# A change to a kernel

A Trainium2 kernel in raw Bass. Each change is traced through the code before it is run; then its result is given, and at the end why.

## The inputs

From the reference program:

~~~python
D_MODEL = 1024
BATCH = 1
SEQ = 256
DEPTH = 2
N_MIXERS = 2
N_RET = (DEPTH + 1) // 2
N_LRU = DEPTH // 2
RET_HEADS = D_MODEL // 256
RET_DK = 256
RET_DV = 2 * RET_DK
RET_QK_W = RET_HEADS * RET_DK
RET_V_W = RET_HEADS * RET_DV
RET_CHUNK = 128
ROPE_BASE = 10000.0
LRU_WIDTH = 1536
LRU_BLOCK = 256
LRU_BLOCKS = LRU_WIDTH // LRU_BLOCK
LRU_CONV = 4
LRU_C = 8.0
D_FF = ((8 * D_MODEL // 3 + 255) // 256) * 256
NORM_EPS = 1e-6
DEPTH_2 = 1
GRID_W = 64
CTX_LEN = 256
D_SSD = D_MODEL
SSD_HEADDIM = 64
SSD_HEADS = D_SSD // SSD_HEADDIM
SSD_GROUPS = 4
SSD_HEADS_PER_GROUP = SSD_HEADS // SSD_GROUPS
SSD_STATE = 128
CONV_W = 5
CHUNK = 128
CONV_DIM = D_SSD + 2 * SSD_GROUPS * SSD_STATE
D_FOURIER = D_MODEL // 2
FOURIER_GROUPS = 4
FOURIER_CH = D_FOURIER // FOURIER_GROUPS
D_MIX = D_SSD + D_FOURIER
D_PROJ = D_SSD + CONV_DIM + 2 * SSD_HEADS + D_FOURIER
N_EXPERT_GROUPS = 4
EXPERTS_PER_GROUP = 8
N_EXPERTS = N_EXPERT_GROUPS * EXPERTS_PER_GROUP
TOP_K_INNER = 2
def setup_inputs(seed=0):
    out = dict(first_inputs(seed))
    for name, value in second_inputs(seed + 1).items():
        if name != "x":
            out[name + "_2"] = value
    return out
def setup_inputs(seed=0):
    import zlib
    import numpy as np
    out = dict(_drawn_inputs(seed))
    spreads = {}
    factors = {'lru_gate_b': 14.461,
     'ctx_2': 4.232,
     'norm1_2': 2.885,
     'conv_b_2': 8.0,
     'd_skip_2': 200.0,
     'ssd_norm_2': 3.546,
     'b_rg_2': 21.957,
     'b_re_2': 18.345,
     'norm2_2': 3.251}
    for name, (base, spread) in spreads.items():
        noise = np.random.default_rng([zlib.crc32(name.encode()), seed]).standard_normal(out[name].shape)
        drawn = base * np.exp(spread * noise) if base else spread * noise
        out[name] = jnp.asarray(drawn.astype(out[name].dtype))
    for name, factor in factors.items():
        out[name] = (out[name] * factor).astype(out[name].dtype)
    return out
~~~

## The kernel

This version passes the check below. Parts that the changes do not touch are left out, as marked.

~~~python
from contextlib import ExitStack
import numpy as np
import concourse.bass as bass
from concourse import mybir
F32 = mybir.dt.float32
F32R = mybir.dt.float32r
I32 = mybir.dt.int32
ALU = mybir.AluOpType
ACT = mybir.ActivationFunctionType
AX_X = mybir.AxisListType.X
P = 128
T = 256
D = 1024
KD = D // P
EPS = 1e-6
HEADS, DK, DV = 4, 256, 512
KV = HEADS * DV // P
LW = 1536
KL = LW // P
LCONV = 4
LPAD = LCONV - 1
FF = 2816
KF = FF // P
SH, SP_, SG_, SN = 16, 64, 4, 128
KX, KB = D // P, SG_ * SN // P
CONV = 5
CPAD = CONV // 2
ND = 2 * SH
FG = 4
NG, NJ, FE = 4, 8, 512
NE = NG * NJ
KE = FE // P
CAP = 64
UNIT = 4096
BPU = UNIT // P
BPC = 8
CHUNK = BPC * P
SPLIT = 3
RING = 6
ROT = 6
# ... lines 41 to 46 left out
for _name, _w in _VEC:
# ... lines 48 to 50 left out
STREAM = [("ret_g", 0, 4), ("ret_v", 0, 4), ("ret_q", 0, 2), ("ret_k", 0, 2), ("mod", 0, 1), ("ret_out", 0, 4),
# ... lines 52 to 54 left out
          ("ssd_f", 0, 1), ("mix_out", 0, 3)]
UNIT_AT, _n = {}, 0
for _name, _first, _count in STREAM:
    for _i in range(_count):
# ... lines 59 to 67 stand in the diff
              for _i in range(_c)]
EXPERT_UNITS = 3 * NE
BODY = 12
TILE, _seq = {}, []
# ... lines 72 to 81 left out
_tiles("ffn_in0", 2 * KF // 2)
_tiles("ffn_out0", 4)
_tiles("lru_u", KL // 2)
_tiles("lru_y", KL // 2)
_tiles("lru_gate", KL)
_tiles("lru_out", 4)
_tiles("ffn_in1", 2 * KF // 2)
_tiles("ffn_out1", 4)
# ... lines 90 to 99 left out
_tiles("ssd_z", 4)
_tiles("ssd_f", 2)
# ... lines 102 to 123 left out
    TILE[_item] = _n
def two_blocks(nc, a, out):
    ctx = ExitStack()
    with ctx:
# ... lines 128 to 131 left out
        def over(of, off, name, *dims):
            return nc.alloc_sbuf_tensor_at(name, [P, *dims], F32R, offset=base[of] + 4 * off)
        def sem(name):
            return ctx.enter_context(nc.semaphore(name))
        ps = ctx.enter_context(nc.psum_tensor("ps", [P, 8, 512], F32))
        base = {}
        ring = [sb(f"ring{s}", [P, UNIT]) for s in range(RING)]
# ... lines 139 to 144 left out
        cst = sb("cst", [P, 2560])
        lnb = sb("lnb", [P, T])
        rstd = sb("rstd", [P, T])
        mod = sb("mod", [P, 6 * KD, 2])
        coef = sb("coef", [P, 3, KD])
        csil = sb("csil", [P, KD, 2])
        act2 = sb("act2", [P, 2, 512])
# ... lines 152 to 154 left out
        wdt = sb("wdt", [P, KD, ND])
        HM = sb("HM", [P, 2 * KD, T])
        SQ = sb("SQ", [P, KD, T])
        work = sb("work", [P, 13888])
        H, M = HM[:, 0:KD, :], HM[:, KD:2 * KD, :]
        flat_hm = HM[:, :, :].rearrange("p a b -> p (a b)")
# ... lines 161 to 168 left out
        def at(off, *dims, of=None):
            return cut((work if of is None else of)[:, off:off + int(np.prod(dims))], *dims)
        def col(name, i=0, n=1, rows=P):
            return vec[0:rows, VOFF[name][0] + i:VOFF[name][0] + i + n]
        q, k, v, sg = at(0, HEADS * 2, T), at(2048, HEADS * 2, T), at(4096, 2, HEADS * DV), at(8192, KV, T)
        rope_tmp = at(2048, 2, 512, of=flat_hm)
        sT = at(3072, 2, 384, of=flat_hm)
        on = at(0, 4, 512, of=flat_sq)
        ost = at(0, 8, 6, of=small)
        omv = at(48, 8, 2, of=small)
        osd, ors = small[:, 64:72], small[:, 72:80]
        rcos, rsin = cst[:, 0:512], cst[:, 512:1024]
# ... lines 181 to 196 stand in the diff
        sp8, nsp8 = small[:, 96:96 + KL], small[:, 108:108 + KL]
        lsp = at(120, 3, KL, of=small)
# ... lines 199 to 204 stand in the diff
        ctxT = at(1560, KD, T)
        xs_lat, b_lat, c_lat = at(1560, KX, T), at(3608, KB, T), at(4632, KB, T)
        xs_tok, b_tok = at(5656, 4, D), at(9752, 2, KB * P)
        mix = at(10776, KX + FG, T)
# ... lines 209 to 234 left out
        slot_full = [sem(f"slot_full{i}") for i in range(RING)]
        slot_used = [sem(f"slot_used{i}") for i in range(RING)]
        bank_full = [sem(f"bank_full{i}") for i in range(ROT)]
        bank_read = [sem(f"bank_read{i}") for i in range(ROT)]
# ... lines 239 to 245 stand in the diff
            "m_ready", "even_head", "y_ready", "exp_arg", "exp_ready", "msk_ready", "route_ready", "moe_init",
            "eq_ready", "sel_ready", "gath_full", "xg_ready", "sc_full", "sc_free", "gu_full", "gs_ready",
            "hs_ready", "ht_full", "ht_ready", "y_full", "yp_ready", "out_done", "dve_step", "act_step")}
        def bank(t):
            return ps[:, t % ROT, :]
# ... lines 251 to 253 left out
        def await_full(eng, t):
            eng.wait_ge(bank_full[t % ROT], t // ROT + 1)
# ... lines 256 to 267 stand in the diff
                 ("h", 6), ("h", 7), ("h", 8)]
        def await_norm(eng, n):
            kind, i = NORMS[n]
            eng.wait_ge(s["h_ready"] if kind == "h" else s["x_ready"], (KD if kind == "h" else 4) * (i + 1))
        block = ctx.enter_context(nc.Block())
        @block.sync
        def _(sp):
# ... lines 275 to 296 stand in the diff
        @block.gpsimd
        def _(pool):
            pool.dma_start(cst[:, :], a["ret_cst"]).then_inc(s["ld_ret"], 16)
            pool.dma_start(iota[:, :], a["glob"][:, 0:CAP]).then_inc(s["ld_glob"], 16)
            pool.dma_start(ident[:, :], a["glob"][:, CAP:CAP + P]).then_inc(s["ld_glob"], 16)
# ... lines 302 to 309 stand in the diff
            pool.dma_start(wroute, a["wroute"]).then_inc(s["ld_route"], 16)
        @block.tensor
        def _(pe):
# ... lines 313 to 322 stand in the diff
                    assert inc is None
                    i.then_inc(left.pop(), 1)
                elif inc is not None:
                    i.then_inc(inc, 1)
            def gemm(name, tile, mtiles, ktiles, src, ready=None, cols=T, per=2, first_block=0, first_tile=0):
                for m in range(mtiles):
                    t = TILE[tile, first_tile + m // per]
                    if m % per == 0:
                        await_room(pe, t)
                    for c in range(ktiles):
                        b = first_block + m * ktiles + c
                        if b % BPU == 0:
                            gemm.w = weights(name, b // BPU)
                        if m == 0 and ready is not None:
                            ready(c)
                        last = c == ktiles - 1 and (m % per == per - 1 or m == mtiles - 1)
                        mm(bank(t)[:, (m % per) * cols:(m % per + 1) * cols], gemm.w[:, (b % BPU) * P:(b % BPU + 1) * P],
# ... lines 340 to 352 stand in the diff
                        if b % BPC == 0:
                            pe.wait_ge(s["w_lo_ready"], n + 1)
                            if n:
                                left.append(s["chunk_used"])
# ... lines 357 to 367 stand in the diff
                    pe.wait_ge(s["csil_ready"], 1)
                for m in range(4):
# ... lines 370 to 379 left out
            def squares_of_input(i):
                return lambda j: pe.wait_ge(s["sq_ready"], 4 * i + j + 1)
            def squares_of_tiles(name):
                return lambda j: await_read(pe, TILE[name, j])
            def turned(t, srcs, last=True):
                for n, src in enumerate(srcs):
                    i = pe.transpose(bank(t)[:, n * P:(n + 1) * P], src, ident[:, :])
                i.then_inc(bank_full[t % ROT], 1)
            pe.wait_ge(s["ones_set"], 1)
            norm_sums(squares_of_input(0))
            split_gemm("ret_g", KV, KD, in_hi, in_lo, input_split(0), tile="g")
            for h in range(HEADS):
# ... lines 392 to 394 left out
                for c in range(KD):
# ... lines 396 to 398 left out
                    if c % 2 == 0:
                        pe.wait_ge(s["w_lo_ready"], n + 1)
                        left.append(s["chunk_used"])
                    wh, wl = (w[:, c % 2 * 512:(c % 2 + 1) * 512] for w in (part_hi(n), part_lo(n)))
                    for tau in range(2):
                        xh, xl = (x[:, c, tau * P:(tau + 1) * P] for x in (in_hi, in_lo))
# ... lines 405 to 412 stand in the diff
                pe.wait_ge(s["rope_done"], 4 + h + 1)
                for c in range(2):
                    mm(bank(t)[:, 0:T], k[:, 2 * h + c, 0:P], q[:, 2 * h + c, :], c == 0, c == 1)
# ... lines 416 to 451 left out
            norm_sums(squares_of_tiles("ffn_out0"))
# ... lines 453 to 471 left out
            gemm("lru_out", "lru_out", KD, KL, lambda c: li[:, c, :], lambda c: pe.wait_ge(s["go_ready"], c // 4 + 1))
# ... lines 473 to 477 left out
            norm_sums(squares_of_tiles("ffn_out1"))
# ... lines 479 to 482 left out
            def turn(m):
# ... lines 484 to 486 left out
                blocks = [wctx[:, m % 2, 0:P], wctx[:, m % 2, P:T]]
# ... lines 488 to 513 stand in the diff
            for n, src in enumerate((a_lat[:, 0:P], a_lat[:, P:T], dtx[:, T:T + P], dtx[:, T + P:2 * T],
                                     dtx[:, 0:P], dtx[:, P:T])):
                i = pe.transpose(bank(t)[:, n * ND:(n + 1) * ND], src, ident[0:ND, 0:ND])
            i.then_inc(bank_full[t % ROT], 1)
            pe.wait_ge(s["xw_ready"], 4)
            await_read(pe, TILE["turn", KX + KB - 1])
            await_read(pe, TILE["turn", KX + KB - 2])
# ... lines 521 to 528 left out
            pe.wait_ge(s["wt_ready"], KX + 2 * KB)
            for kind, i in head_order():
# ... lines 531 to 543 left out
                else:
# ... lines 545 to 553 left out
                    dm, par = decm[:, i % 2], i % 2
                    state_of = h0[:, i // 4, :]
                    lo = (i % 4) * SP_
# ... lines 557 to 563 left out
            def fourier(g):
                t = TILE["dft", 3 * g]
                await_room(pe, t)
                if g == 0:
                    await_read(pe, TILE["ssd_f", 1])
# ... lines 569 to 574 left out
                for n, (tau, part, tab) in enumerate(((0, 0, clx), (1, 0, clx), (0, 1, slx), (1, 1, slx))):
                    lo = tau * 256 + part * P
# ... lines 577 to 580 left out
                mm(bank(t + 2)[:, 0:T], wfour[:, g, :], spec[:, g % 2, :], True, True, bank_full[(t + 2) % ROT])
            fourier(0)
            norm_sums(squares_of_input(6))
            for g in range(1, FG):
# ... lines 585 to 590 stand in the diff
            t = TILE["route", 0]
            for tau in range(2):
                for half in range(2):
                    tt = TILE["t_tok", 2 * tau + half]
# ... lines 595 to 614 left out
            def scatter(use0, n0, par):
                for part in range(4):
                    pe.wait_ge(s["sc_free"], use0 + (n0 + max(part, 1) + 1))
# ... lines 618 to 622 left out
            def gather(par, count):
                pe.wait_ge(s["sel_ready"], count)
# ... lines 625 to 631 left out
            with pe.Fori(0, n_rounds) as r:
                with pe.Fori(0, EXPERT_UNITS // BODY) as b:
                    turns = r * (EXPERT_UNITS // BODY) + b
# ... lines 635 to 644 stand in the diff
                                pe.wait_ge(s["yp_ready"], pair + 1)
                                scatter(turns * 10, 5 * par, 1 - par)
# ... lines 647 to 652 left out
                        pe.wait_ge(s["sc_free"], turns * 10 + (5 * par + 5))
# ... lines 654 to 664 left out
                        for c in range(KE):
                            for half in range(2):
                                for e in range(2):
                                    lo = c * D + half * 512
# ... lines 669 to 675 left out
        def _(act):
            steps = [0]
            def fn(o, i, f, inc=None, **kw):
                x = act.activation(o, i, f, **kw)
                if inc is not None:
                    x.then_inc(inc, 1)
                return x
# ... lines 683 to 686 left out
            def read(t, o, f=ACT.Copy, cols=512, **kw):
                await_full(act, t)
# ... lines 689 to 691 left out
            def squares(src, ready):
                for j in range(4):
                    ready(j)
                    fn(pairs(SQ, j), pairs(src, j), ACT.Square, s["sq_ready"])
            def inv_rms(n):
                act.wait_ge(s["stats_full"], n + 1)
                if n and n != 9:
# ... lines 699 to 704 stand in the diff
                    fn(dst(c), dst(c), ACT.Identity, s["h_ready"], scale=gain(c), bias=shift(c))
            def mixer_out(name, before=None):
                for j in range(4):
# ... lines 708 to 710 left out
                    await_full(act, t)
                    fn(pairs(M, j), bank(t), ACT.Copy)
                    fn(pairs(SQ, j), bank(t), ACT.Square, bank_read[t % ROT])
            def x_after(i):
                return lambda j: act.wait_ge(s["x_ready"], 4 * i + j + 1)
            chunk = [0]
# ... lines 717 to 726 stand in the diff
                    act.wait_ge(s["h_ready"], KD * i + c + 1)
                    fn(in_hi[:, c, :], H[:, c, :], ACT.Copy, s["in_hi_ready"])
# ... lines 729 to 739 left out
            for j in range(8):
                h, tau = divmod(j, 2)
                weights_hi(chunks_by("ret_v", h))
                read(TILE["v", j], v[:, tau, h * DV:(h + 1) * DV])
            act.wait_ge(s["lsp_dve"], 1)
# ... lines 745 to 750 stand in the diff
            mixer_out("ret_out")
# ... lines 752 to 771 left out
            for j in range(KL // 2):
                t = TILE["lru_u", j]
                weights_hi(chunks_by("lru_u", j))
                await_full(act, t)
# ... lines 776 to 779 left out
            for n in range(KL // 2):
                for gate in range(2):
                    t = TILE["lru_gate", 2 * n + gate]
                    await_full(act, t)
# ... lines 784 to 789 left out
            for n in range(3):
                for i in range(4 * n, 4 * n + 4):
                    if i == 0:
                        await_read(act, TILE["lru_gate", KL - 1])
                        await_read(act, TILE["lru_gate", KL - 2])
# ... lines 795 to 812 left out
            act.wait_ge(s["ld_ctx"], 16)
            squares(ctxT, lambda j: None)
            inv_rms(8)
# ... lines 816 to 822 stand in the diff
                await_full(act, t)
# ... lines 824 to 835 left out
            def turned_tile(m):
                t = TILE["turn", m]
                await_full(act, t)
                if m < KX:
                    fn(xs_tok[:, :, m * P:(m + 1) * P], cut(bank(t), 4, P), ACT.Copy, bank_read[t % ROT])
                else:
# ... lines 842 to 858 stand in the diff
            act.wait_ge(s["dt_dve"], 2)
            fn(dta, dtc, ACT.Ln, s["dt_act"])
# ... lines 861 to 868 stand in the diff
            act.wait_ge(s["tok6_ready"], 1)
            for h in range(SH):
                t = TILE["row", h]
                await_full(act, t)
# ... lines 873 to 876 left out
                if h >= 2:
                    if h % 2 == 0:
                        act.wait_ge(s["even_head"], h // 2)
                    else:
                        await_full(act, TILE["y", (h - 2) // 2])
# ... lines 882 to 887 left out
            squares(xs_lat, lambda j: act.wait_ge(s["y_ready"], KX))
# ... lines 889 to 909 left out
            def gathered(count):
                act.wait_ge(s["gath_full"], count)
# ... lines 912 to 929 left out
        def _(dve):
# ... lines 931 to 935 left out
            def tt(o, x, y, op, inc=None):
                i = dve.tensor_tensor(out=o, in0=x, in1=y, op=op)
                if inc is not None:
                    i.then_inc(inc, 1)
                return i
# ... lines 941 to 945 left out
            def stt(o, x, sc, y, op0, op1, inc=None):
                i = dve.scalar_tensor_tensor(out=o, in0=x, scalar=sc, in1=y, op0=op0, op1=op1)
                if inc is not None:
                    i.then_inc(inc, 1)
                return i
            MUL, ADD, SUB, MAX, EQ = ALU.mult, ALU.add, ALU.subtract, ALU.max, ALU.is_equal
            def log1p_end(e, w, l, x, o):
# ... lines 953 to 959 left out
                settle(stt(o, x, 0.0, o, MAX, ADD))
            chunk = [0]
            def weights_lo(upto):
# ... lines 963 to 969 stand in the diff
                dve.wait_ge(s["rstd_ready"], n + 1)
                for c in range(KD):
                    if gain is None:
# ... lines 973 to 975 left out
            def add_normed(n, gain):
                dve.wait_ge(s["rstd_ready"], n + 1)
# ... lines 978 to 991 left out
            dve.wait_ge(s["ld_x"], 16)
# ... lines 993 to 999 stand in the diff
            ts(lsp[:, 1, :], lsp[:, 0, :], 1.0, ADD, inc=s["lsp_dve"])
# ... lines 1001 to 1005 left out
            dve.wait_ge(s["ld_ret"], 16)
# ... lines 1007 to 1012 stand in the diff
                    tt(rope_tmp[:, 0, :], bank(t), rcos, MUL)
                    i = tt(rope_tmp[:, 1, :], bank(t), rsin, MUL, bank_read[t % ROT])
# ... lines 1015 to 1017 left out
            def decayed(h):
                t = TILE[f"s{h}", 0]
                await_full(dve, t)
                tt(sT[:, h % 2, :], bank(t)[:, 0:384], decay[:, h, :], MUL, bank_read[t % ROT])
            def head_norm(h):
                for tau in range(2):
                    j, t = 2 * h + tau, TILE[f"o{h}", tau]
                    await_full(dve, t)
# ... lines 1026 to 1032 left out
            def gated(h):
                for tau in range(2):
                    t = TILE[f"t{h}", tau]
                    await_full(dve, t)
# ... lines 1037 to 1047 left out
            def ffn(layer):
                input_lo(2 * layer + 1)
                for j in range(KF // 2):
# ... lines 1051 to 1053 left out
                    await_full(dve, tu)
                    hid, hi = cut(act2[:, j % 2, :], 2, T), hid_hi[:, 2 * j:2 * j + 2, :]
# ... lines 1056 to 1058 left out
                first, count = CHUNK_AT[f"ffn_out{layer}"]
# ... lines 1060 to 1065 left out
            await_full(dve, TILE["ffn_out0", 3])
            dve.memset(upad[:, :, 0:LPAD], 0.0).then_inc(s["pads_zero"], 1)
            for i in range(KL):
                weights_lo(chunks_by("lru_u" if i < KL // 2 else "lru_y", i % (KL // 2)))
                await_read(dve, TILE["lru_u", i // 2])
# ... lines 1071 to 1079 left out
            await_read(dve, TILE["lru_gate", KL - 1])
            dve.wait_ge(s["uc_ready"], KL)
# ... lines 1082 to 1089 left out
            for n in range(3):
# ... lines 1091 to 1095 left out
                if n == 0:
                    for j in range(KL // 2):
                        await_read(dve, TILE["lru_y", j])
# ... lines 1099 to 1101 left out
            normed(6, lambda c: X[:, c, :], lambda c: H[:, c, :], gain_of(6))
            ffn(1)
            add_normed(7, gain_of(7))
# ... lines 1105 to 1116 stand in the diff
                lo = 0 if m < KX + KB else 1
                await_read(dve, TILE["ssd_in", m])
# ... lines 1119 to 1123 left out
                for kk in range(1, CONV):
                    x = stt(o, src[kk], col("conv_w", kk * 16 + m), o, MUL, ADD,
                            s["conv_ready"] if kk == CONV - 1 else None)
# ... lines 1127 to 1145 stand in the diff
            for half in range(2):
                lo, hi = half * T, half * T + T
                dst = dtc[:, 0:T] if half == 0 else a_lat[:, :]
                fw = dtc[:, T:2 * T]
                settle(dve.tensor_tensor_scan(fw, dtb[:, 0:T], dta[:, lo:hi], 0.0, MUL, ADD))
                if half == 0:
                    ts(stot, fw[:, T - 1:T], 1.0, MUL)
# ... lines 1153 to 1162 stand in the diff
            await_read(dve, t)
            ts(nega[:, :, :], tok6[:, 0:2, :], -1.0, MUL, inc=s["tok6_ready"])
            for m in range(KX):
                await_read(dve, TILE["turn", m])
            await_full(dve, TILE["ssd_f", 1])
# ... lines 1168 to 1171 left out
            def y_out(pair):
                t = TILE["y", pair]
                await_full(dve, t)
# ... lines 1175 to 1177 left out
                if pair == 0:
                    for j in range(4):
                        await_read(dve, TILE["ssd_z", j])
                tt(yx, yx, mix[:, pair, :], MUL, s["y_ready"])
            dve.wait_ge(s["ld_ssd"], 16)
            await_full(dve, TILE["state", SG_ - 1])
            for h in range(SH):
                if h % 4 == 0:
                    t = TILE["cb", h // 4]
                    await_full(dve, t)
# ... lines 1188 to 1201 left out
                if h >= 2:
                    if h % 2 == 0:
                        dve.wait_ge(s["even_head"], h // 2)
                    else:
                        await_full(dve, TILE["y", (h - 2) // 2])
# ... lines 1207 to 1218 left out
            for j in range(4):
                t = TILE["mix_out", j]
                await_full(dve, t)
# ... lines 1222 to 1231 left out
            await_full(dve, t)
# ... lines 1233 to 1285 left out
            await_full(dve, t)
# ... lines 1287 to 1305 left out
            def scatter_add(use0, n0):
                for part in range(4):
                    dve.wait_ge(s["sc_full"], use0 + (n0 + part + 1))
                    m2 = macc[:, 2 * part:2 * part + 2, :]
                    tt(m2, m2, cut(ps[:, 6 + (n0 + part) % 2, :], 2, T), ADD, s["sc_free"])
            def select(lo, par, count):
# ... lines 1312 to 1314 left out
                dve.wait_ge(s["eq_ready"], count)
                tt(cut(SGb[:, par, :], 4, CAP), cut(S2[:, par, :], 4, CAP), gc, MUL, s["sel_ready"])
            select(0, 0, 1)
            with dve.Fori(0, n_rounds) as r:
                with dve.Fori(0, EXPERT_UNITS // BODY) as b:
                    turns = r * (EXPERT_UNITS // BODY) + b
                    for par in range(2):
# ... lines 1322 to 1327 left out
                        dve.wait_ge(s["sc_full"], turns * 10 + (5 * par + 5))
                        dve.tensor_copy(SGt[:, par, :], ps[:, 6 + (5 * par + 4) % 2, 0:T]).then_inc(s["sc_free"], 1)
# ... lines 1330 to 1354 left out
def _constants():
# ... lines 1356 to 1375 left out
    off = f(-1.0e30)
# ... lines 1377 to 1384 left out
def _layout(i):
    one = {n: np.asarray(x) for n, x in i.items()}
    wr = one["ret_w_in"][0]
    lo = 2 * HEADS * DK
# ... lines 1389 to 1414 left out
    dense = np.concatenate([parts[name][first:first + n] for name, first, n in STREAM])
    experts = []
# ... lines 1417 to 1420 left out
    def put(name, x, rows=P):
        off, n = VOFF[name]
# ... lines 1423 to 1461 left out
~~~

## The check

Each version is built for the chip and then run in the instruction-level simulator with its race detector on. The run must end, and the outputs must be finite and agree with the reference within bounds. A version can fail by a data race, a semaphore race, a deadlock, NaN or inf, wrong values, a read of memory that it has not written, or a refusal by the build. The simulator fills memory that was never written with NaN and refuses most reads of bytes that still belong to an earlier tile.

## Change 1, to the kernel above

~~~diff
--- before.py
+++ after.py
@@ -59,9 +59,17 @@
         UNIT_AT[_name, _first + _i] = _n + _i
     _n += _count
 DENSE = _n
+DENSE_SLOTS, SSD_SLOTS = 5, 4
+SLOT = [u % DENSE_SLOTS if u < UNIT_AT["ssd_xs", 0] else (u - UNIT_AT["ssd_xs", 0]) % SSD_SLOTS for u in range(DENSE)]
+TURN = [SLOT[:u].count(SLOT[u]) for u in range(DENSE)]
+DENSE_USES = [SLOT.count(i) for i in range(RING)]
+CAT_SLOT, PART_SLOT = 4, 5
+EXPERT_SLOT = [2, 4, 5, 3, 0, 1]
 CHUNK_AT, _n = {}, 0
-for _name, _blocks_of in (("ret_g", KV * KD), ("ret_v", KV * KD), ("ffn_in0", 2 * KF * KD), ("ffn_out0", KF * KD),
-                          ("lru_u", KL * KD), ("lru_y", KL * KD), ("ffn_in1", 2 * KF * KD), ("ffn_out1", KF * KD)):
+for _name, _blocks_of in (("ret_g", KV * KD), ("ret_v", KV * KD), ("ret_q", KD * KD), ("ret_k", KD * KD),
+                          ("ffn_in0", 2 * KF * KD), ("ffn_out0", KF * KD), ("lru_u", KL * KD), ("lru_y", KL * KD),
+                          ("ffn_in1", 2 * KF * KD), ("ffn_out1", KF * KD), ("ssd_xs", KX * KD), ("ssd_b", KB * KD),
+                          ("ssd_c", KB * KD), ("ssd_z", KX * KD), ("ssd_f", FG * KD)):
     CHUNK_AT[_name] = _n, _blocks_of // BPC
     _n += _blocks_of // BPC
 CHUNK_UNIT = [(UNIT_AT[_name, _i * BPC // BPU], _i * BPC % BPU * P) for _name, (_f, _c) in CHUNK_AT.items()
@@ -181,16 +189,15 @@
         decay = at(1024, HEADS, 384, of=flat_cst)
         in_hi, in_lo = over("HM", KD * T, "in_hi", KD, T), over("SQ", 0, "in_lo", KD, T)
         hid_hi, hid_lo = over("work", 0, "hid_hi", KF, T), over("work", KF * T, "hid_lo", KF, T)
-        w_at = [("cst", 0), ("work", 2 * KF * T), ("HM", 0)]
+        w_at = [("ring5", 0), ("ring5", 2 * CHUNK), ("HM", 0)]
         w_hi = [over(of, off, f"w_hi{n}", CHUNK) for n, (of, off) in enumerate(w_at)]
         w_lo = [over(of, off + CHUNK, f"w_lo{n}", CHUNK) for n, (of, off) in enumerate(w_at)]
-        ret_hi = [over(of, off, f"ret_hi{n}", CHUNK) for n, (of, off) in enumerate((("work", 0), ("work", 2048), ("act2", 0)))]
-        ret_lo = [over("work", off, f"ret_lo{n}", CHUNK) for n, off in enumerate((1024, 3072, 12288))]
-        RET_CHUNKS = CHUNK_AT["ffn_in0"][0]
+        cst_hi, cst_lo = over("cst", 0, "cst_hi", CHUNK), over("cst", CHUNK, "cst_lo", CHUNK)
+        SSD_CHUNKS = CHUNK_AT["ssd_xs"][0]
         def part_hi(n):
-            return ret_hi[n % SPLIT] if n < RET_CHUNKS else w_hi[(n - RET_CHUNKS) % SPLIT]
+            return cst_hi if n >= SSD_CHUNKS and n % SPLIT == 2 else w_hi[n % SPLIT]
         def part_lo(n):
-            return ret_lo[n % SPLIT] if n < RET_CHUNKS else w_lo[(n - RET_CHUNKS) % SPLIT]
+            return cst_lo if n >= SSD_CHUNKS and n % SPLIT == 2 else w_lo[n % SPLIT]
         upad, uc, gy, li = at(0, KL, LPAD + T), at(3108, KL, T), at(6180, KL, T), at(9252, KL, T)
         la = at(0, KL, T)
         lr_tail = at(12324, KL - KD, T)
@@ -199,6 +206,8 @@
         def r_tiles(i, n=1):
             return M[:, i:i + n, :] if i < KD else lr_tail[:, i - KD:i - KD + n, :]
         hcat = cut(flat_hm, KD, 2 * T)
+        cat_hi, cat_lo = over(f"ring{CAT_SLOT}", 0, "cat_hi", KD, 2 * T), over("HM", 0, "cat_lo", KD, 2 * T)
+        wdt_hi, wdt_lo = over("act2", T, "wdt_hi", KD, ND), over("act2", 512 + T, "wdt_lo", KD, ND)
         pad3 = at(0, 3, 2, T + 2 * CPAD)
         conv2 = at(1024, 2, 2, T, of=flat_sq)
         wctx = act2[:, :, 0:T]
@@ -239,7 +248,7 @@
         s = {n: sem(n) for n in (
             "ld_x", "ld_vec", "ld_glob", "ld_ret", "ld_ssd", "ld_ctx", "ld_wdt", "ld_wfour", "ld_route",
             "ones_set", "csil_ready", "w_hi_ready", "w_lo_ready", "chunk_used", "in_hi_ready", "in_lo_ready",
-            "sq_ready", "stats_full", "rstd_ready", "scaled_ready", "h_ready", "x_ready", "rope_done",
+            "sq_ready", "stats_full", "rstd_ready", "scaled_ready", "h_ready", "x_ready", "rope_done", "cat_hi_ready", "cat_lo_ready", "wdt_hi_ready", "wdt_lo_ready",
             "on_ready", "omv_ready", "osd_ready", "pads_zero", "uc_ready", "lsp_dve", "lsp_act", "a_ready",
             "th_ready", "lsq_arg", "lsq_ready", "go_ready", "mod_full", "mod_ready", "conv_ready", "wt_ready",
             "dt_dve", "dt_act", "dt_ready", "tok6_ready", "xw_ready", "ea_ready", "dec_ready",
@@ -256,12 +265,14 @@
         def await_read(eng, t):
             eng.wait_ge(bank_read[t % ROT], t // ROT + 1)
         def chunks_by(name, j):
+            if name == "ssd_in":
+                return min(CHUNK_AT["ssd_xs"][0] + j + 3, CHUNK_AT["ssd_z"][0] + 2)
             first, count = CHUNK_AT[name]
             if name == "ret_v":
-                return min(first + 4 * (j + 1) + 2, first + count)
+                return first + 4 * (j + 1) + 2
             blocks = 2 * (j + 1) * (KF if name.startswith("ffn_out") else KD)
             upto = first + -(-blocks // BPC) + 2
-            return min(upto, first + count) if name.startswith("ffn_out") or name == "lru_y" else upto
+            return min(upto, first + count) if name.startswith("ffn_out") or name in ("lru_y", "ret_k", "ssd_f") else upto
         def rstd_of(n):
             return act2[:, 0, 0:T] if n == 9 else rstd[:, :]
         NORMS = [("h", 0), ("x", 0), ("h", 1), ("x", 1), ("h", 2), ("x", 2), ("h", 3), ("x", 3), ("h", 4), ("h", 5),
@@ -275,22 +286,35 @@
             sp.dma_start(vec[:, :], a["vec"]).then_inc(s["ld_vec"], 16)
             sp.dma_start(X[:, :, :], a["x"]).then_inc(s["ld_x"], 16)
             for u in range(DENSE):
-                if u >= RING:
-                    sp.wait_ge(slot_used[u % RING], u // RING)
-                sp.dma_start(ring[u % RING][:, :], a["dense"][u]).then_inc(slot_full[u % RING], 16)
-            def expert_round(r):
-                with sp.Fori(0, EXPERT_UNITS // BODY) as b:
-                    for j in range(BODY):
-                        u = DENSE + j
-                        sp.wait_ge(slot_used[u % RING], b * (BODY // RING) + r * (EXPERT_UNITS // RING) + u // RING)
-                        sp.dma_start(ring[u % RING][:, :], a["experts"][bass.ds(b * BODY + j, 1)]
-                                     .rearrange("u p n -> (u p) n")).then_inc(slot_full[u % RING], 16)
-            expert_round(0)
+                if TURN[u]:
+                    sp.wait_ge(slot_used[SLOT[u]], TURN[u])
+                sp.dma_start(ring[SLOT[u]][:, :], a["dense"][u]).then_inc(slot_full[SLOT[u]], 16)
+            def load_expert(n, unit):
+                i = EXPERT_SLOT[n]
+                sp.dma_start(ring[i][:, :], a["experts"][bass.ds(unit, 1)].rearrange("u p n -> (u p) n")).then_inc(
+                    slot_full[i], 16)
+            def expert_rest(done):
+                with sp.Fori(0, EXPERT_UNITS // RING - 1) as b:
+                    for n in range(RING):
+                        early = 2 if n >= RING - 2 else 1
+                        sp.wait_ge(slot_used[EXPERT_SLOT[n]], b + done + (DENSE_USES[EXPERT_SLOT[n]] + early))
+                        load_expert(n, b * RING + n + RING)
+            for n in range(RING):
+                if EXPERT_SLOT[n] in (CAT_SLOT, PART_SLOT):
+                    await_full(sp, TILE["ssd_f", 1])
+                if EXPERT_SLOT[n] != PART_SLOT:
+                    sp.wait_ge(slot_used[EXPERT_SLOT[n]], DENSE_USES[EXPERT_SLOT[n]])
+                load_expert(n, n)
+            expert_rest(0)
             sp.wait_ge(s["route_ready"], 1)
             n_rounds = sp.value_load(rounds[0:1, 0:1], min_val=1, max_val=T // CAP)
             with sp.If(n_rounds > 1):
                 with sp.Fori(1, n_rounds) as r:
-                    expert_round(r)
+                    for n in range(RING):
+                        early = 1 if n >= RING - 2 else 0
+                        sp.wait_ge(slot_used[EXPERT_SLOT[n]], r * (EXPERT_UNITS // RING) + (DENSE_USES[EXPERT_SLOT[n]] + early))
+                        load_expert(n, n)
+                    expert_rest(r * (EXPERT_UNITS // RING))
             sp.wait_ge(s["h_ready"], KD * 9)
             sp.dma_start(out, H).then_inc(s["out_done"], 16)
             sp.wait_ge(s["out_done"], 16)
@@ -302,8 +326,9 @@
             pool.dma_start(upper[:, :], a["glob"][:, CAP + P:CAP + 2 * P]).then_inc(s["ld_glob"], 16)
             pool.dma_start(wdt[:, :, :], a["wdt"]).then_inc(s["ld_wdt"], 16)
             await_read(pool, TILE["ffn_out1", 3])
+            pool.dma_start(ctxT, a["ctx"]).then_inc(s["ld_ctx"], 16)
+            await_full(pool, TILE["ssd_f", 1])
             pool.dma_start(cst[:, 0:2048], a["ssd_cst"]).then_inc(s["ld_ssd"], 16)
-            pool.dma_start(ctxT, a["ctx"]).then_inc(s["ld_ctx"], 16)
             pool.wait_ge(s["tok6_ready"], 1)
             pool.dma_start(wfour, a["wfour"]).then_inc(s["ld_wfour"], 16)
             pool.wait_ge(s["y_ready"], KX)
@@ -313,10 +338,10 @@
             left = []
             def weights(name, i):
                 u = UNIT_AT[name, i]
-                pe.wait_ge(slot_full[u % RING], 16 * (u // RING + 1))
-                if 0 < u < DENSE - 1:
-                    left.append(slot_used[(u - 1) % RING])
-                return ring[u % RING]
+                pe.wait_ge(slot_full[SLOT[u]], 16 * (TURN[u] + 1))
+                if u:
+                    left.append(slot_used[SLOT[u - 1]])
+                return ring[SLOT[u]]
             def mm(o, l, r, start, stop, inc=None):
                 i = pe.matmul(o, l, r, start=start, stop=stop)
                 if left:
@@ -340,13 +365,13 @@
                            src(c), c == 0, c == ktiles - 1, bank_full[t % ROT] if last else None)
             def input_split(i):
                 return lambda c: pe.wait_ge(s["in_lo_ready"], KD * i + c + 1)
-            def split_gemm(name, mtiles, ktiles, hi, lo, ready=None, tile=None):
+            def split_gemm(name, mtiles, ktiles, hi, lo, ready=None, tile=None, per=2, cols=T, first_tile=0, first_block=0):
                 for m in range(mtiles):
-                    t = TILE[tile or name, m // 2]
-                    if m % 2 == 0:
+                    t = TILE[tile or name, first_tile + m // per]
+                    if m % per == 0:
                         await_room(pe, t)
                     for c in range(ktiles):
-                        b = m * ktiles + c
+                        b = first_block + m * ktiles + c
                         if b % BPU == 0:
                             weights(name, b // BPU)
                         n = CHUNK_AT[name][0] + b // BPC
@@ -357,11 +382,11 @@
                         if m == 0 and ready is not None:
                             ready(c)
                         wh, wl = (w[:, b % BPC * P:(b % BPC + 1) * P] for w in (part_hi(n), part_lo(n)))
-                        o = bank(t)[:, (m % 2) * T:(m % 2 + 1) * T]
+                        o = bank(t)[:, (m % per) * cols:(m % per + 1) * cols]
                         mm(o, wh, hi[:, c, :], c == 0, False)
                         mm(o, wh, lo[:, c, :], False, False)
                         mm(o, wl, hi[:, c, :], False, c == ktiles - 1,
-                           bank_full[t % ROT] if c == ktiles - 1 and m % 2 == 1 else None)
+                           bank_full[t % ROT] if c == ktiles - 1 and m % per == per - 1 else None)
             def modulation(i):
                 w = weights("mod", i)
                 if i == 0:
@@ -405,8 +430,8 @@
                         mm(bank(t + tau), xh, wh, c == 0, False)
                         mm(bank(t + tau), xl, wh, False, False)
                         mm(bank(t + tau), xh, wl, False, c == KD - 1, bank_full[(t + tau) % ROT] if c == KD - 1 else None)
-            gemm("ret_q", "q", 8, KD, lambda c: H[:, c, :])
-            gemm("ret_k", "k", 8, KD, lambda c: H[:, c, :])
+            split_gemm("ret_q", KD, KD, in_hi, in_lo, tile="q")
+            split_gemm("ret_k", KD, KD, in_hi, in_lo, tile="k")
             def scores(h):
                 t = TILE[f"s{h}", 0]
                 await_room(pe, t)
@@ -488,26 +513,29 @@
                 if m < KX:
                     blocks += [xs_lat[:, m, 0:P], xs_lat[:, m, P:T]]
                 turned(t, blocks)
+            def cat_ready(c):
+                pe.wait_ge(s["cat_lo_ready"], KD + c + 1)
             for m in range(KX + KB):
                 name, i = ("ssd_xs", m) if m < KX else ("ssd_b", m - KX)
-                gemm(name, "ssd_in", 1, KD, lambda c: hcat[:, c, :],
-                     (lambda c: pe.wait_ge(s["h_ready"], KD * 5 + c + 1)) if m == 0 else None, cols=2 * T, per=1,
-                     first_block=i * KD, first_tile=m)
+                split_gemm(name, 1, KD, cat_hi, cat_lo, cat_ready if m == 0 else None, tile="ssd_in", per=1, cols=2 * T,
+                           first_tile=m, first_block=i * KD)
                 if m >= TURN_LAG:
                     turn(m - TURN_LAG)
             t = TILE["ssd_dt", 0]
             await_room(pe, t)
-            pe.wait_ge(s["ld_wdt"], 16)
+            pe.wait_ge(s["wdt_lo_ready"], 1)
             for c in range(KD):
-                mm(bank(t)[0:ND, :], wdt[:, c, :], hcat[:, c, :], c == 0, c == KD - 1,
-                   bank_full[t % ROT] if c == KD - 1 else None)
+                o = bank(t)[0:ND, :]
+                mm(o, wdt_hi[:, c, :], cat_hi[:, c, :], c == 0, False)
+                mm(o, wdt_hi[:, c, :], cat_lo[:, c, :], False, False)
+                mm(o, wdt_lo[:, c, :], cat_hi[:, c, :], False, c == KD - 1, bank_full[t % ROT] if c == KD - 1 else None)
+            lat_hi, lat_lo = cat_hi[:, :, T:2 * T], cat_lo[:, :, T:2 * T]
             for m in range(KB):
-                gemm("ssd_c", "ssd_in", 1, KD, lambda c: hcat[:, c, T:2 * T], per=1, first_block=m * KD,
-                     first_tile=KX + KB + m)
+                split_gemm("ssd_c", 1, KD, lat_hi, lat_lo, tile="ssd_in", per=1, first_tile=KX + KB + m, first_block=m * KD)
                 if m < TURN_LAG:
                     turn(KX + KB - TURN_LAG + m)
-            gemm("ssd_z", "ssd_z", KX, KD, lambda c: hcat[:, c, T:2 * T])
-            gemm("ssd_f", "ssd_f", FG, KD, lambda c: hcat[:, c, T:2 * T])
+            split_gemm("ssd_z", KX, KD, lat_hi, lat_lo)
+            split_gemm("ssd_f", FG, KD, lat_hi, lat_lo)
             t = TILE["dt_tok", 0]
             await_room(pe, t)
             pe.wait_ge(s["dt_ready"], 1)
@@ -585,6 +613,7 @@
                 fourier(g)
             gemm("mix_out", "mix_out", KD, KX + FG, lambda c: mix[:, c, :],
                  lambda c: pe.wait_ge(s["h_ready"], KD * 6 + c + 1) if c < KX else await_read(pe, TILE["dft", 3 * (c - KX) + 2]))
+            left.append(slot_used[SLOT[DENSE - 1]])
             norm_sums(squares_of_input(7))
             pe.wait_ge(s["ld_route"], 16)
             pe.wait_ge(s["h_ready"], KD * 8)
@@ -635,10 +664,10 @@
                     for par in range(2):
                         pair = turns * 2 + par
                         def expert_weights(j):
-                            u = DENSE + 6 * par + j
-                            pe.wait_ge(slot_full[u % RING], turns * (16 * BODY // RING) + 16 * (u // RING + 1))
-                            left.append(slot_used[(u - 2) % RING])
-                            return ring[u % RING]
+                            i = EXPERT_SLOT[j]
+                            pe.wait_ge(slot_full[i], turns * (16 * BODY // RING) + 16 * (DENSE_USES[i] + par + 1))
+                            left.append(slot_used[EXPERT_SLOT[(j - 2) % RING]])
+                            return ring[i]
                         pe.wait_ge(s["xg_ready"], pair * 2 + 2)
                         for up in range(2):
                             if up:
@@ -699,6 +728,10 @@
                     await_norm(act, n - 1)
                 settle(fn(lnb[:, :], ps[:, STAT, 0:T], ACT.Ln, scale=1.0 / D, bias=col("eps")))
                 fn(rstd_of(n), lnb[:, :], ACT.Exp, s["rstd_ready"], scale=-0.5)
+            def cat_split(k, lo):
+                for c in range(KD):
+                    act.wait_ge(s["h_ready"], KD * (4 + k) + c + 1)
+                    fn(cat_hi[:, c, lo:lo + T], hcat[:, c, lo:lo + T], ACT.Copy, s["cat_hi_ready"])
             def modulated(k, dst, gain, shift):
                 for c in range(KD):
                     act.wait_ge(s["scaled_ready"], KD * k + c + 1)
@@ -717,10 +750,10 @@
             def weights_hi(upto):
                 for n in range(chunk[0], upto):
                     u, lo = CHUNK_UNIT[n]
-                    act.wait_ge(slot_full[u % RING], 16 * (u // RING + 1))
+                    act.wait_ge(slot_full[SLOT[u]], 16 * (TURN[u] + 1))
                     if n >= SPLIT:
                         act.wait_ge(s["chunk_used"], n - SPLIT + 1)
-                    fn(part_hi(n)[:, :], ring[u % RING][:, lo:lo + CHUNK], ACT.Copy, s["w_hi_ready"])
+                    fn(part_hi(n)[:, :], ring[SLOT[u]][:, lo:lo + CHUNK], ACT.Copy, s["w_hi_ready"])
                 chunk[0] = max(chunk[0], upto)
             def input_hi(i):
                 for c in range(KD):
@@ -745,6 +778,7 @@
             fn(lsp[:, 0, :], lsp[:, 0, :], ACT.Exp, s["lsp_act"], scale=-1.0)
             act.wait_ge(s["lsp_dve"], 2)
             fn(lsp[:, 2, :], lsp[:, 1, :], ACT.Ln, s["lsp_act"])
+            weights_hi(CHUNK_AT["ffn_in0"][0])
             for j in range(2 * HEADS):
                 act.wait_ge(s["omv_ready"], j + 1)
                 fn(osd[:, j:j + 1], omv[:, j, 1:2], ACT.Sqrt, s["osd_ready"], bias=col("eps"))
@@ -816,7 +850,11 @@
             squares(X, x_after(3))
             inv_rms(9)
             modulated(0, lambda c: hcat[:, c, 0:T], lambda c: coef[:, 0, c:c + 1], lambda c: mod[:, c, 1:2])
+            cat_split(0, 0)
             modulated(1, lambda c: hcat[:, c, T:2 * T], lambda c: coef[:, 1, c:c + 1], lambda c: mod[:, c, 0:1])
+            cat_split(1, T)
+            act.wait_ge(s["ld_wdt"], 16)
+            fn(wdt_hi[:, :, :], wdt[:, :, :], ACT.Copy, s["wdt_hi_ready"])
             act.wait_ge(s["pads_zero"], 2)
             def padded(m):
                 t = TILE["ssd_in", m]
@@ -842,17 +880,20 @@
                     g = m - KX
                     fn(b_tok[:, :, g * P:(g + 1) * P], cut(bank(t)[:, 0:T], 2, P), ACT.Copy, bank_read[t % ROT])
             for m in range(KX + KB):
+                weights_hi(chunks_by("ssd_in", m))
                 padded(m)
                 if m >= TURN_LAG:
                     turned_tile(m - TURN_LAG)
                 if m >= 1:
                     silu_tile(m - 1)
             for m in range(KB):
+                weights_hi(chunks_by("ssd_in", KX + KB + m))
                 padded(KX + KB + m)
                 if m < TURN_LAG:
                     turned_tile(KX + KB - TURN_LAG + m)
                 silu_tile(KX + KB + m - 1)
             silu_tile(KX + 2 * KB - 1)
+            weights_hi(CHUNK_AT["ssd_z"][0] + 3)
             act.wait_ge(s["dt_dve"], 1)
             fn(dtb, dtb, ACT.Exp, s["dt_act"], scale=-1.0)
             fn(elog, col("a_log", rows=ND), ACT.Exp, s["dt_act"])
@@ -861,8 +902,10 @@
             act.wait_ge(s["dt_dve"], 3)
             fn(dtc[:, 0:T], dtc[:, 0:T], ACT.Exp, s["dt_act"])
             for j in range(4):
+                weights_hi(chunks_by("ssd_z", j))
                 read(TILE["ssd_z", j], pairs(mix, j), ACT.Silu)
             for j in range(2):
+                weights_hi(chunks_by("ssd_f", j))
                 read(TILE["ssd_f", j], pairs(mix, 4 + j))
             for g in range(SG_):
                 read(TILE["state", g], h0[:, g, :])
@@ -963,7 +1006,7 @@
                 for n in range(chunk[0], upto):
                     u, lo = CHUNK_UNIT[n]
                     dve.wait_ge(s["w_hi_ready"], n + 1)
-                    tt(part_lo(n)[:, :], ring[u % RING][:, lo:lo + CHUNK], part_hi(n)[:, :].bitcast(F32), SUB,
+                    tt(part_lo(n)[:, :], ring[SLOT[u]][:, lo:lo + CHUNK], part_hi(n)[:, :].bitcast(F32), SUB,
                        s["w_lo_ready"])
                 chunk[0] = max(chunk[0], upto)
             def normed(n, src, dst, gain=None):
@@ -993,7 +1036,7 @@
             normed(0, lambda c: X[:, c, :], lambda c: H[:, c, :], gain_of(0))
             weights_lo(1)
             input_lo(0)
-            weights_lo(CHUNK_AT["ffn_in0"][0])
+            weights_lo(CHUNK_AT["ret_q"][0])
             ap = col("a_param", 0, KL)
             stt(lsp[:, 0, :], ap, -1.0, ap, MUL, MAX, s["lsp_dve"])
             dve.wait_ge(s["lsp_act"], 1)
@@ -1007,6 +1050,7 @@
             for kind, dst in (("q", q), ("k", k)):
                 for h in range(HEADS):
                     t = TILE[kind, h]
+                    weights_lo(chunks_by(f"ret_{kind}", h))
                     await_full(dve, t)
                     if t > TILE["q", 0]:
                         dve.wait_ge(s["rope_done"], t - TILE["q", 0])
@@ -1105,12 +1149,19 @@
             dve.wait_ge(s["mod_full"], 12)
             bm = col("b_mod", 0, 6 * KD).unsqueeze(2).to_broadcast([P, 6 * KD, 2])
             settle(tt(mod[:, :, :], ps[:, MODB, 0:12 * KD].rearrange("p (a b) -> p a b", b=2), bm, ADD))
-            for n, (chunk, which, gain) in enumerate(((1, 1, "norm1"), (1, 0, "norm1"), (4, 0, "norm2"))):
-                i = stt(coef[:, n, :], mod[:, chunk * KD:(chunk + 1) * KD, which], 1.0, col(gain, 0, KD), ADD, MUL)
+            for n, (sixth, which, gain) in enumerate(((1, 1, "norm1"), (1, 0, "norm1"), (4, 0, "norm2"))):
+                i = stt(coef[:, n, :], mod[:, sixth * KD:(sixth + 1) * KD, which], 1.0, col(gain, 0, KD), ADD, MUL)
             settle(i)
             dve.wait_ge(s["ld_ctx"], 16)
             normed(8, lambda c: ctxT[:, c, :], lambda c: hcat[:, c, 0:T])
             normed(9, lambda c: X[:, c, :], lambda c: hcat[:, c, T:2 * T])
+            for of in range(2):
+                for c in range(KD):
+                    part = slice(of * T, (of + 1) * T)
+                    dve.wait_ge(s["cat_hi_ready"], KD * of + c + 1)
+                    tt(cat_lo[:, c, part], hcat[:, c, part], cat_hi[:, c, part].bitcast(F32), SUB, s["cat_lo_ready"])
+            dve.wait_ge(s["wdt_hi_ready"], 1)
+            tt(wdt_lo[:, :, :], wdt[:, :, :], wdt_hi[:, :, :].bitcast(F32), SUB, s["wdt_lo_ready"])
             dve.memset(pad3[:, :, :, 0:CPAD], 0.0)
             dve.memset(pad3[:, :, :, CPAD + T:], 0.0).then_inc(s["pads_zero"], 1)
             def conv(m):
@@ -1127,19 +1178,24 @@
                     if kk < CONV - 1:
                         settle(x)
             for m in range(KX + KB):
+                weights_lo(chunks_by("ssd_in", m))
                 conv(m)
             t = TILE["ssd_dt", 0]
             await_full(dve, t)
             ts(dtx, bank(t)[0:ND, :], col("dt_bias", rows=ND), ADD, inc=bank_read[t % ROT])
             for m in range(KX + KB, KX + 2 * KB):
+                weights_lo(chunks_by("ssd_in", m))
                 conv(m)
+            z_chunk = CHUNK_AT["ssd_z"][0]
             await_read(dve, t)
             dve.wait_ge(s["wt_ready"], KX + 2 * KB)
             stt(dtb, dtx, -1.0, dtx, MUL, MAX, s["dt_dve"])
             dve.wait_ge(s["dt_act"], 2)
             ts(dtc, dtb, 1.0, ADD, inc=s["dt_dve"])
             dve.wait_ge(s["dt_act"], 3)
+            weights_lo(z_chunk + 3)
             log1p_end(dtb, dtc, dta, dtx, scr)
+            weights_lo(z_chunk + 6)
             settle(ts(sneg, elog, -1.0, MUL))
             dve.memset(dtb, 1.0)
             settle(ts(dta, scr, sneg, MUL))
@@ -1153,10 +1209,12 @@
                 settle(dve.tensor_tensor_scan(dtx[:, 0:T][:, ::-1], dtb[:, 0:T], dta[:, lo:hi][:, ::-1], 0.0, MUL, ADD))
                 settle(ts(dst, fw, col("forward", rows=ND), MUL))
                 settle(stt(dst, dtx[:, 0:T], col("backward", rows=ND), dst, MUL, ADD))
+                weights_lo(z_chunk + 8 + 2 * half)
             ts(dtc[:, 0:T], dtc[:, 0:T], stot, SUB, -1.0, MUL, inc=s["dt_dve"])
             dve.wait_ge(s["dt_act"], 4)
             tt(dtx[:, 0:T], dtc[:, 0:T], scr[:, 0:T], MUL)
             ts(dtx[:, T:2 * T], scr[:, T:2 * T], 1.0, MUL, inc=s["dt_ready"])
+            weights_lo(CHUNK_AT["ssd_f"][0] + CHUNK_AT["ssd_f"][1])
             t = TILE["dt_tok", 0]
             await_full(dve, t)
             dve.tensor_copy(tok6[:, :, :].rearrange("p a b -> p (a b)"), bank(t)[:, 0:6 * ND]).then_inc(bank_read[t % ROT], 1)
~~~

### Trace

1. The hunks in order.
   - Tables: `SLOT`, `TURN`, `DENSE_USES`, `EXPERT_SLOT` replace `u % RING`. `CHUNK_AT` gains ret_q, ret_k and the ssd weights.
   - Buffers: chunk parts move to ring5 and HM 0. `cst_hi`/`cst_lo` serve later chunks. New are `cat_hi`, `cat_lo`, `wdt_hi`, `wdt_lo`.
   - Semaphores: four names added. `chunks_by` gains names and caps.
   - SP: slot waits rewritten, and the expert loop is peeled.
   - Pool: `ctxT` is loaded first, `ssd_cst` after ssd_f.
   - PE: `split_gemm` gains per/cols/first arguments. ret_q, ret_k, ssd_* and dt go split. The last dense release now comes right after mix_out, and expert slots are remapped.
   - ACT: `cat_split`, more `weights_hi` calls.
   - DVE: `weights_lo` calls, cat and wdt low parts, `chunk` renamed to `sixth`.

2. Chunk buffers. `CHUNK` = 8·128 = 1024 elements. `w_at` gives hi0 at ring5 0..1023, lo0 at 1024..2047, hi1 at 2048..3071 and lo1 at 3072..4095. ring5 holds `UNIT` = 4096, so both pairs fit exactly. Pair 2 is HM 0..2047, which is H. Dense units before ssd_xs use u % 5, slots 0..4, and later ones slots 0..3, so no dense load touches ring5. That part closes.

3. Ring counts. `TURN[u]` is the number of earlier uses of the slot. SP waits `slot_used[SLOT[u]] >= TURN[u]`, and PE waits for 16·(TURN+1). PE releases unit u-1 with one of the first two matmuls of unit u, and the added `left.append(slot_used[SLOT[DENSE - 1]])` releases the final one. Each dense use gets one release, so this closes.

4. Expert counts. Order [2, 4, 5, 3, 0, 1]. For j = 0 PE appends the release of `EXPERT_SLOT[4]` = slot 0, for j = 1 that of slot 1, as j-2 wraps. In the very first turn slots 0 and 1 therefore each get one extra increment, with no preceding expert use. SP uses `early = 2` for n = 4, 5 and 1 otherwise: the extra increment is counted. At b = 0, n = 4 it needs DENSE_USES + 2, met at the release for the second pass. This closes as well.

5. H under pair 2. Chunk n = 2 has no `chunk_used` wait, since `if n >= SPLIT` is false, and `w_hi[2]` covers H[:, 0:4]. Could it overwrite H before `input_lo(0)` reads it? The ACT calls between `input_hi` and the ret_v loop are left out (729 to 739), so whether an `in_lo_ready` wait stands there cannot be told. This stays open and carries no weight.

6. ret_q and ret_k operands. Before, `gemm("ret_q", ..., lambda c: H[:, c, :])` read HM 0..2047. Now `split_gemm("ret_q", KD, KD, in_hi, in_lo, tile="q")` reads `in_hi = over("HM", KD * T, ...)`. With KD·T = 2048, `in_hi` is HM 2048..4095, and in_hi[:, 0:4, :] is HM 2048..3071. `in_lo` is SQ 0..2047.
   Who else writes HM 2048 onward in this phase? The unchanged line is `rope_tmp = at(2048, 2, 512, of=flat_hm)`. `flat_hm` is the whole of HM flattened, so `rope_tmp` is HM 2048..3071, exactly the bytes of in_hi[:, 0:4, :]. `at` adds no offset: it slices `[:, off:off + 1024]` of `flat_hm`.

7. Does anything hold the rope writes until PE has finished ret_k? The first DVE trip, kind q, h = 0, is:
   - `weights_lo(chunks_by("ret_q", 0))`: blocks = 2·1·8 = 16, upto = first + 2 + 2, so low parts of chunks q0..q3 are made.
   - `await_full(dve, t)`: tile q0 is full after m = 0 and m = 1, which are chunks q0 and q1.
   - The `rope_done` wait is skipped for the first tile.
   - `tt(rope_tmp[:, 0, :], bank(t), rcos, MUL)` writes HM 2048..2559, and the next `tt` writes 2560..3071.

   PE meanwhile goes to m = 2 in tile q1. Its `await_room` concerns a different bank. It waits `w_lo_ready` for chunk q2, already supplied before the rope write, and then issues `mm(o, wh, hi[:, c, :], ...)` with c = 0, reading HM 2048..2303. Chunk q3 for m = 3 is also ready. No wait joins these reads to the rope writes in either direction: DVE waited only for tile q0, while the later matmuls need only weights and a bank.

8. Could the weight pipeline order them by accident? Making chunk q3 high needs `chunk_used >= n - 2`, the first matmul of chunk q1. That precedes tile q0 being full and says nothing of q2 or q3. The next `weights_lo`, for h = 1, yields q4 and comes after the first rope work. Thus m = 2 and m = 3 are unordered with the rope write, and m = 4 to 7 and all of ret_k read `in_hi` after `rope_tmp` replaced half of it. Middle trip: tile q2 reads in_hi[:, 0:4] holding bank·cos and bank·sin values. Nobody restores them. The later `rope_done` waits order DVE's own work on the temporaries and PE's later `scores`, not PE's reads of `in_hi`. The Trainium skill's architecture page says engines run in parallel and are tied only by semaphores, so this is a real overlap on SBUF.

9. Was it safe before? ret_g and ret_v are the earlier readers of `in_hi`. Tile q0 full follows them in PE program order, and MATMULs complete in that order by the TensorE page. The old q and k sources lay at HM 0..2047, disjoint from `rope_tmp`. The change to the operand alone creates the overlap.

10. Progress up to here. ACT posts `lsp_act` twice before `weights_hi(CHUNK_AT["ffn_in0"][0])`, and DVE makes its low parts trip by trip. Each chunk waits only for a release three chunks back, so no cycle stops the run before the rope step.

11. Later places, briefly. `cat_lo` at HM 0 with KD·2T = 4096 elements rewrites `hcat` in place, after `cat_hi` of the same c via `cat_hi_ready`. Pair 2 moves to cst from `SSD_CHUNKS`, with `ssd_cst` deferred until ssd_f is full. `wdt_hi` at act2 256..511 and `wdt_lo` at 768..1023 avoid `wctx`, columns 0..255 of each half. All of this comes after the rope step.

12. Weighing. The rope write against PE's `in_hi` reads is unordered on every schedule and early in the run. Corrupt q and k would also follow as wrong values, but the race detector meets the unordered pair first. The H question of step 5 would be of the same kind. The forecast is a data race on HM 2048..3071 between DVE's `rope_tmp` and PE's ret_q matmuls.

Verdict before the run: it fails with a data race (chance of passing: 3 in 100).

### Result

The version failed with a data race.

~~~text
RaceCondition: Single-core race (core 0)
WRITE(HM) without proper synchronization with prior op READ(in_hi_49) which is PE instruction #635, but this WRITE is only synchronized with PE instructions through #632.
Prior Instruction I-1146 :  PE Matmult out=[dt.float32@ps_set+2560:[[4096, 128], [1, 256]]] in=[dt.float32r@in_hi_49_set:[[2048, 128], [1, 256]], dt.float32r@w_lo1_57_set:[[1024, 128], [1, 128]]] start_tensor_calc=False stop_tensor_calc=False tile_size=(128, 128) tile_position=(0, 0) 
Current Instruction I-9857 : DVE TensorTensor wait:S[bank_full4]>=3 out=[dt.float32@HM_set+2048:[[4096, 128], [1, 512]]] in=[dt.float32@ps_set+2048:[[4096, 128], [1, 512]], dt.float32@cst_set:[[2560, 128], [1, 512]]] op=AluOpType.mult 
~~~

## Trying a fix

Step 7 found it: I-9857 is the first `rope_tmp` write (HM+2048), synchronized through PE #632; #635 reads `in_hi` with `w_lo1` for chunk q2. `work` 12288..13311, left by `ret_lo`, is free. Separately, DVE's `weights_lo(z_chunk + 6)` precedes `dt_dve` 3, for which ACT waits holding only z+3.

~~~diff
--- before.py
+++ after.py
@@ -180,5 +180,5 @@
             return vec[0:rows, VOFF[name][0] + i:VOFF[name][0] + i + n]
         q, k, v, sg = at(0, HEADS * 2, T), at(2048, HEADS * 2, T), at(4096, 2, HEADS * DV), at(8192, KV, T)
-        rope_tmp = at(2048, 2, 512, of=flat_hm)
+        rope_tmp = at(12288, 2, 512)
         sT = at(3072, 2, 384, of=flat_hm)
         on = at(0, 4, 512, of=flat_sq)
@@ -900,4 +900,5 @@
             act.wait_ge(s["dt_dve"], 2)
             fn(dta, dtc, ACT.Ln, s["dt_act"])
+            weights_hi(CHUNK_AT["ssd_z"][0] + 10)
             act.wait_ge(s["dt_dve"], 3)
             fn(dtc[:, 0:T], dtc[:, 0:T], ACT.Exp, s["dt_act"])
~~~

`rope_tmp` now ends at 13312 of 13888, past q, k, v and sg, so no rope write meets `in_hi`. ACT supplies the ten high parts that DVE asks for before the third `dt_dve`; chunk z+9 needs only the first matmul of z+7, whose low part DVE makes without ACT's `Exp`. The risks are a left-out user of that tail, room for the z tiles, and a later fault in the cat or expert parts. Chance of passing: 72 in 100.

The patched version passed the check.

The run confirms that the two hunks together pass the check; the patched version was not run on a chip, and neither hunk is proven alone. The patch cures both faults and undoes nothing of the change. "needs only the first matmul of z+7" is false: chunk z+9 also needs ssd_f's unit in its slot. "is free" rests partly on left-out lines. ACT's `Exp` now follows seven more high parts; moving DVE's z calls below `dt_dve` 3 could mend that place instead.

## Why change 1 failed

The rule comes from the message and the code: a DVE write needs a wait covering every earlier PE read of the same bytes. Before the change, `gemm("ret_q", "q", 8, KD, lambda c: H[:, c, :])` read HM 0..2047, and that kept the same rope lines apart from the ret_q and ret_k reads; the ret_g and ret_v reads of `in_hi` were ordered by the wait for tile q0.

The second rule comes from the printed waits alone: an engine must make every part that another needs before that one posts the count it waits for. ACT had made high parts below `CHUNK_AT["ssd_z"][0] + 3` when it waited for `dt_dve` 3. DVE posts that count with `ts(dtc[:, 0:T], dtc[:, 0:T], stot, ...)`, after calls for the low parts below z+10. No message shows this cycle, because the race ended the run first.

A chip would be harmed by the race (not run). The low part of chunk q4 is made only after the first rope write, so m = 4 to 7 and ret_k would multiply overwritten input. The Trainium skill's overview ties engines only by semaphores.

The trace in hindsight. Steps 6 and 7 decided it and hold: the overlap, then the missing wait between tile q0's rope and PE at m = 2. Step 5 rested on left-out lines and the message does not speak of it, but the patched version keeps the same chunk buffers and the same early order and passes, so the check finds no race there. Step 10's "waits only for a release three chunks back" is false as worded, since `weights_hi` also waits for `slot_full`; the run did reach the rope step. Step 11 passed over the dt section too quickly: it looked at buffers and left the order of `weights_lo(z_chunk + 6)` and `dt_dve` untraced. By the printed code that is a later wait cycle in the failing version, never reached because the race came first.

To carry over. When a matmul is switched to another copy of its input, list every scratch view over that copy's bytes and check that each writer is ordered after the last matmul that reads those bytes, not only after the output tile that it awaits. When two engines make the halves of one chunk, also check that neither asks for a half that the other makes only after a count that the asking engine has still to post.
